# A change to a kernel

A Trainium2 kernel in raw Bass. Each change is traced through the code before it is run; then its result is given, and at the end why.

## The inputs

From the reference program:

~~~python
D_MODEL = 1024
BATCH = 1
SEQ = 256
DEPTH = 2
N_MIXERS = 2
N_MAMBA = (DEPTH + 1) // 2
N_MOBA = DEPTH // 2
SSM_EXPAND = 2
SSM_D_INNER = SSM_EXPAND * D_MODEL
SSM_HEAD_DIM = 64
SSM_HEADS = SSM_D_INNER // SSM_HEAD_DIM
SSM_GROUPS = 8
SSM_HEADS_PER_GROUP = SSM_HEADS // SSM_GROUPS
SSM_STATE = 128
SSM_CONV = 4
SSM_CHUNK = 256
SSM_CONV_DIM = SSM_D_INNER + 2 * SSM_GROUPS * SSM_STATE
SSM_IN_DIM = SSM_D_INNER + SSM_CONV_DIM + SSM_HEADS
ATTN_HEAD_DIM = 64
ATTN_HEADS = D_MODEL // ATTN_HEAD_DIM
MOBA_BLOCK = 256
MOBA_TOPK = 3
MOBA_Q_CHUNK = 16
ALIBI_MAX_BIAS = 8.0
D_FF = 2816
RMS_EPS = 1e-6
N_CONV_LAYERS = (DEPTH + N_MIXERS - 1) // N_MIXERS
N_NSA_LAYERS = DEPTH // N_MIXERS
CONV_WIDTH = 31
N_HEADS = 16
HEAD_DIM = 64
N_KV = 4
GROUP = N_HEADS // N_KV
ROT_DIM = HEAD_DIM // 4
ROPE_THETA = 500000.0
CMP_LEN = 32
CMP_STRIDE = 16
CMP_HIDDEN = 256
SEL_LEN = 64
SEL_TOPK = 16
WINDOW = 512
Q_BLOCK = 128
FFN_CONV_WIDTH = 3
EPS = 1e-6
PROJ_COLS = sum(PROJ_SIZES)
def setup_inputs(seed=0):
    out = dict(first_inputs(seed))
    for name, value in second_inputs(seed + 1).items():
        if name != "x":
            out[name + "_2"] = value
    return out
def setup_inputs(seed=0):
    import zlib
    import numpy as np
    out = dict(_drawn_inputs(seed))
    spreads = {}
    factors = {'ssm_conv_b': 6.036,
     'ssm_d': 4.882,
     'ssm_norm_w': 2.967,
     'conv_b_pw1_2': 3.838,
     'conv_ln_b_2': 4.021,
     'nsa_q_norm_2': 8.0,
     'nsa_kc_norm_2': 8.0,
     'nsa_ks_norm_2': 8.0,
     'nsa_kw_norm_2': 8.0,
     'nsa_pe_k_2': 8.0,
     'ffn_b_dw_2': 4.318}
    for name, (base, spread) in spreads.items():
        noise = np.random.default_rng([zlib.crc32(name.encode()), seed]).standard_normal(out[name].shape)
        drawn = base * np.exp(spread * noise) if base else spread * noise
        out[name] = __import__('jax').numpy.asarray(drawn.astype(out[name].dtype))
    for name, factor in factors.items():
        out[name] = (out[name] * factor).astype(out[name].dtype)
    return out
~~~

## The kernel

This version passes the check below. Parts that the changes do not touch are left out, as marked.

~~~python
from contextlib import ExitStack
import numpy as np
import concourse.bass as bass
from concourse import mybir
F32 = mybir.dt.float32
BF16 = mybir.dt.bfloat16
F32R = mybir.dt.float32r
ALU = mybir.AluOpType
ACT = mybir.ActivationFunctionType
AX_X = mybir.AxisListType.X
P = 128
L = 256
D = 1024
KD = D // P
FF = 2816
NF = FF // P
PAIRS = NF // 2
INNER = 2048
KI = INNER // P
SH = 32
# ... lines 21 to 23 left out
HD = 64
# ... lines 25 to 28 left out
SLOT = 2048
RING = 6
MRING = 3
GATE_SLOT = 8
MSLOTS = 12
# ... lines 34 to 39 stand in the diff
AT_SLOT = {}
SLOTS = 0
for _name, _n in LAYERS:
    AT_SLOT[_name] = SLOTS
# ... lines 44 to 47 left out
for _name, _n in [("norm_g", 6 * KD), ("mod_b", 6 * 24), ("conv_w", 4 * 32), ("conv_b", 32),
                  ("dt_bias", SH), ("a_log", SH), ("ssm_d", KI), ("ssm_norm", KI), ("final_g", KD),
# ... lines 50 to 102 left out
    def link(self, ins, behind=0):
# ... lines 104 to 106 left out
def build(nc, x_in, c_in, vec_in, small_in, con_in, mod_in, w_in, out):
    with ExitStack() as ctx:
        def sb(name, shape, dt=F32):
            return ctx.enter_context(nc.sbuf_tensor(name, shape, dt))
        def sem(name):
            return ctx.enter_context(nc.semaphore(name))
        ring = sb("ring", [P, RING, SLOT])
        mring = sb("mring", [P, MRING, 2, D])
# ... lines 115 to 129 left out
        cact = sb("cact", [P, D])
# ... lines 131 to 133 left out
        def part(at, *shape):
            n = int(np.prod(shape))
            assert at + n <= ARENA
            v = arena[:, at:at + n]
            if len(shape) == 2:
                return v.rearrange("p (a b) -> p a b", a=shape[0])
            if len(shape) == 3:
                return v.rearrange("p (a b c) -> p a b c", a=shape[0], b=shape[1])
            return v
        def rounded(name, at, *shape):
            assert at + int(np.prod(shape)) <= ARENA
            return nc.alloc_sbuf_tensor_at(name, [P, *shape], F32R, offset=arena_at + 4 * at)
        LS = L + 2
        act_buf = part(0, 2, L)
        hid_hi = rounded("hid_hi", 2 * L, 4, L)
        hid_lo = rounded("hid_lo", 6 * L + 160, 4, L)
        cp = part(10 * L + 160, 2, 2, LS)
        Hs_hi = rounded("Hs_hi", 32 * L, KD, LS)
        Hs_lo = nc.alloc_sbuf_tensor_at("Hs_lo", [P, KD, LS], F32R, offset=h_at)
        sqr = part(32 * L + KD * LS, 5, L)
        row = rstd[:, L:2 * L]
        H_lo = nc.alloc_sbuf_tensor_at("H_lo", [P, KD, L], F32R, offset=h_at)
        SPLIT_AT = [ARENA - 2 * SLOT * i for i in (1, 2, 3)]
        w_hi = [rounded(f"w_hi{i}", a, SLOT) for i, a in enumerate(SPLIT_AT)]
        w_lo = [rounded(f"w_lo{i}", a + SLOT, SLOT) for i, a in enumerate(SPLIT_AT)]
# ... lines 159 to 165 stand in the diff
        id_bf = nc.alloc_sbuf_tensor_at("id_bf", [P, P], BF16, offset=arena_at + 4 * (at + TRI + SH))
        mask_bf = nc.alloc_sbuf_tensor_at("mask_bf", [P, P], BF16, offset=arena_at + 4 * (at + TRI + 3 * SH))
        at += TRI + 5 * SH
# ... lines 169 to 174 left out
        H_hi_ssm = rounded("H_hi_ssm", at, KD, L)
        XT = part(at, 2, INNER)
        assert at + KD * L <= SPLIT_AT[1]
        dtw_hi = rounded("dtw_hi", 11200, KD, SH)
        dtw_lo = rounded("dtw_lo", 11456, KD, SH)
# ... lines 180 to 185 left out
        Q = part(0, KD, L)
        K = part(2048, KD, L)
        QR = part(2048, KD, L)
# ... lines 189 to 195 left out
        nmax = part(8192 + 4 * TRI, PBUF, 2, 2)
        psum_ = part(8192 + 4 * TRI + 4 * PBUF, PBUF, 2, 2)
        HR = nc.alloc_sbuf_tensor_at("HR", [P, KD * L + 2 * L], F32, offset=h_at)
# ... lines 199 to 205 stand in the diff
        KW = part(10642, 2, L)
        KC = part(11154, 2, L)
        VC = part(11666, 2, L)
# ... lines 209 to 229 left out
        row1 = part(5120, L)
        CV_hi = rounded("CV_hi", 0, KD, L)
        CV_lo = rounded("CV_lo", 5120 + L + 160, KD, L)
        tail3 = part(7424, 3, L)
        cg = sb("cg", [P, KD])
        fg2 = sb("fg2", [P, KD, 2])
        rt1 = sb("rt1", [P, 2])
# ... lines 237 to 247 stand in the diff
                DIAG[m, tap] = diag_home[h][:, i, :]
                if chunks and chunks[-1][:2] == [h, m] and chunks[-1][4] < 5:
                    chunks[-1][4] += 1
                else:
                    chunks.append([h, m, i, tap, 1])
        acc = ctx.enter_context(nc.psum_tensor("acc", [P, 4, 512], F32))
        gu = ctx.enter_context(nc.psum_tensor("gu", [P, 4, 512], F32))
        up, stat, misc = gu[:, 0:2, :], gu[:, 2, :], gu[:, 3, :]
        def acc_t(m):
            return acc[:, m // 2, (m % 2) * L:(m % 2 + 1) * L]
# ... lines 258 to 264 left out
        slot_landed = [sem(f"slot_landed{i}") for i in range(RING)]
        mod_landed = [sem(f"mod_landed{i}") for i in range(MRING)]
        late_landed = [sem(f"late_landed{i}") for i in range(MRING)]
# ... lines 268 to 284 left out
        spread_ready = sem("spread_ready")
# ... lines 286 to 315 left out
        y_free = sem("y_free")
# ... lines 317 to 336 left out
        factor_ready = sem("factor_ready")
        plain_ready = sem("plain_ready")
        glu_scaled = sem("glu_scaled")
        glu_ready = sem("glu_ready")
# ... lines 341 to 346 left out
        cvhi_ready = sem("cvhi_ready")
        cvlo_ready = sem("cvlo_ready")
        xr_ready = sem("xr_ready")
# ... lines 350 to 356 stand in the diff
            return s if s < 2 else None if (s - 2) % 3 == 2 else 2 + 2 * ((s - 2) // 3) + (s - 2) % 3
        ROUNDS = (PAIRS - 1) // 2
        TURN = {"ffn0": 0, "ssm": 0, "ffn1": 2, "ffn2": 2, "moba": 2, "ffn3": 0, "conf": 0, "cffn0": 0, "nsa": 1, "cffn1": 1}
        TURN_AT = {AT_SLOT[name]: turn for name, turn in TURN.items()}
        FFNS = ("ffn0", "ffn1", "ffn2", "ffn3", "cffn0", "cffn1")
        SQ_AT = dict(zip(FFNS, (0, 2 * KD, 3 * KD, 5 * KD, 8 * KD, 10 * KD + 7)))
        FREE_AT = dict(zip(FFNS, (0, NF + 24, 2 * NF + 24, 3 * NF + 36, 4 * NF + 36, 5 * NF + 46)))
        FOLDS = {"ffn0": 8, "ffn1": 36, "ffn2": 48}
        def slot_of(f):
            return f if f < 2 else 2 + 3 * ((f - 2) // 2) + f % 2
        def square_at(m):
            return m if m < 5 else m - 4
        def buffer_of(n0, s):
            if n0 == AT_SLOT["ssm"] and s < 24:
                return s % 2
            return (s + TURN_AT[n0]) % 3
# ... lines 373 to 377 left out
        def pairs_nsa():
            for j in range(KD):
                h = j // 4 * 8 + j % 4
                g = h // 4
                for b, (k, vc) in enumerate(((KS, 0), (KW, 256))):
# ... lines 383 to 385 left out
        def _(sp):
            sp.dma_start(cact[:, :], c_in).then_inc(c_landed, 16)
            sp.dma_start(vec[:, :], vec_in).then_inc(vec_landed, 16)
            def load_mod(n, m, wait):
                if wait is not None:
                    sp.wait_ge(mod_used, wait)
                sp.dma_start(mring[:, n % MRING, :, :], mod_in[m]).then_inc(mod_landed[n % MRING], 16)
            for n in range(MRING):
                load_mod(n, n, None)
            sp.dma_start(ring[:, 0, :], w_in[0]).then_inc(slot_landed[0], 16)
            for n in range(MRING, GATE_SLOT):
                load_mod(n, n, n - MRING + 1)
            sp.dma_start(X[:, :, :], x_in).then_inc(x_landed, 16)
            for j in range(1, RING):
                sp.dma_start(ring[:, j, :], w_in[j]).then_inc(slot_landed[j], 16)
# ... lines 401 to 403 left out
            with sp.Fori(1, SLOTS // RING) as it:
                for j in range(RING):
                    sp.wait_ge(slot_done, (it - 1) * RING + j + 1)
                    sp.dma_start(ring[:, j, :], w_in[it * RING + j]).then_inc(slot_landed[j], 16)
# ... lines 408 to 411 left out
        def _(pool):
            def load_mods(n0, n1):
                for n in range(n0, n1):
                    pool.wait_ge(mod_used, n - MRING + 1)
                    pool.dma_start(mring[:, n % MRING, :, :], mod_in[MOD_ORDER[n]]).then_inc(late_landed[n % MRING], 16)
            def attention(units, base, Pb, out=None):
                def low(j):
                    pool.wait_ge(ohi_ready, base["o"] + j + 1)
                    pool.tensor_tensor(O_lo[:, j, :], O[:, j, :], O_hi[:, j, :].bitcast(F32), ALU.subtract).then_inc(h_ready, 1)
                units = list(units)
                per = len(units) // KD
                for u in range(len(units) + 1):
                    if u < len(units):
                        b = u % PBUF
                        pool.wait_ge(norm_ready, base["u"] + u + 1)
                        for tt, (c0, c1) in enumerate(((0, P), (P, TRI))):
# ... lines 428 to 436 left out
            def ssm(n0):
# ... lines 438 to 442 left out
                load_mods(2 * MSLOTS + MRING, 2 * MSLOTS + 8 + MRING)
                for m in range(KI):
                    pool.wait_ge(y_free, m + 1)
# ... lines 446 to 454 left out
            def diagonals(h, m, i, tap, n):
                if (h, i) == (0, 0):
                    pool.wait_ge(mod_used, NMOD * MSLOTS)
# ... lines 458 to 461 left out
            def ffn(name):
                i = FFNS.index(name)
                for m in range(1, KD):
                    pool.wait_ge(sq_ready, SQ_AT[name] + m + 1)
# ... lines 466 to 473 stand in the diff
                        diagonals(*chunks[f - 2])
# ... lines 475 to 489 stand in the diff
            ffn("ffn2")
            load_mods(5 * MSLOTS + MRING, NMOD * MSLOTS)
            attention(pairs_moba(), UNITS["moba"], Pb_moba)
            ffn("ffn3")
            pool.wait_ge(cv_ready, KD)
            for m in range(KD):
                pool.tensor_tensor(X[:, m, :], X[:, m, :], row1, ALU.mult).then_inc(xr_ready, 1)
# ... lines 497 to 500 left out
        def _(pe):
            state = dict(h=0, free=0, sq=0, misc=0, split=0, hid=0, rcp=0, presum=0, conv=0)
            mm = pe.matmul
            def landed(n, it=0):
                pe.wait_ge(slot_landed[n % RING], 16 * (n // RING + 1) + it * 16)
                return ring[:, n % RING, :]
            def sum_tiles(src, n, presum=True):
# ... lines 508 to 510 left out
                for m in range(n):
# ... lines 512 to 516 left out
                    for tt in range(2):
                        ins = mm(stat[:, tt:tt + 1], src[:, m, tt * P:(tt + 1) * P], ones[:, 0:1],
# ... lines 519 to 521 left out
            def spread_root(bank=stat):
# ... lines 523 to 527 left out
                ins.then_inc(spread_ready, 1)
            def norm(presum=True):
                sum_tiles(H, KD, presum)
            def pair(n, bank, src, it=0, first=False, inc=True):
                w = landed(n, it)
                for k in range(KD):
                    if first:
                        state["h"] += 1
                        pe.wait_ge(h_ready, state["h"])
                    for e in range(2):
# ... lines 538 to 543 stand in the diff
                mm(dst, hi, x_lo, start=False, stop=False, skip_group_check=True)
                return mm(dst, lo, x_hi, start=False, stop=stop, skip_group_check=True)
            def ffn(name):
                f0, s0 = state["free"], state["split"]
                n0 = AT_SLOT[name]
                i = FFNS.index(name)
                width = L if name[0] == "c" else LS
                def gate_up(s, it=0):
# ... lines 552 to 555 left out
                    for k in range(KD):
                        if s == 0:
                            state["h"] += 1
                            pe.wait_ge(h_ready, state["h"])
                        if s == 1 and k == 5:
# ... lines 561 to 570 stand in the diff
                    pe.wait_ge(sq_added, 7 * (i + 1))
                    for tt in range(2):
                        ins = mm(acc[:, 3, tt:tt + 1], sqr[:, 0, tt * P:(tt + 1) * P], ones[:, 0:1], start=(tt == 0),
                                 stop=True, skip_group_check=True)
                    ins.then_inc(stat_ready, 1)
                def clear():
                    for b in range(4):
                        if b == 3:
                            pe.wait_ge(row_ready, i + 1)
                        mm(acc[:, b, :], zeros[:, 0:P], zeros[:, 0:1].to_broadcast([P, 512]), start=True, stop=True,
                           skip_group_check=True)
                def down(s, p, it=0, last=False):
                    pe.wait_ge(split_ready, s0 + s + 1 + it * 6)
                    pe.wait_ge(hid_ready, f0h + 2 * p + 2 + it * 4)
                    for m in range(KD):
                        for e in range(2):
                            h = (2 * p + e) % 4
                            ins = three(acc_t(m), buffer_of(n0, s), slice((e * KD + m) * P, (e * KD + m + 1) * P),
# ... lines 589 to 597 left out
                with pe.Fori(0, ROUNDS) as it:
# ... lines 599 to 606 left out
            def project_parts(n0, s0, x_hi, x_lo):
                for s in range(s0, s0 + 4):
                    state["split"] += 1
                    pe.wait_ge(split_ready, state["split"])
                    for k in range(KD):
# ... lines 612 to 614 left out
                        for e in range(2):
                            ins = three(acc[:, s - s0, e * L:(e + 1) * L], buffer_of(n0, s),
                                        slice(k * L + e * P, k * L + (e + 1) * P), x_hi[:, k, :], x_lo[:, k, :],
# ... lines 618 to 624 left out
            def ssm(n0):
# ... lines 626 to 642 left out
                for k in range(KD):
                    for tt in range(2):
                        dst, rows = misc[:, tt * SH:(tt + 1) * SH], slice(tt * P, (tt + 1) * P)
# ... lines 646 to 677 left out
                def y(j):
                    pe.wait_ge(w_ready, j + 1)
                    if j >= 2:
                        pe.wait_ge(y_free, j - 1)
                    dst = [up[e * HD:(e + 1) * HD, j % 2, 0:L] for e in range(2)]
# ... lines 683 to 714 left out
                for m in range(KD):
# ... lines 716 to 724 left out
                    if m == 0:
                        pe.wait_ge(sqz_added, KI - 1)
# ... lines 727 to 743 left out
            def attention(units, base, Pb, out=None):
# ... lines 745 to 747 left out
                for u in range(n + LAG + 1):
# ... lines 749 to 769 left out
                    if u >= LAG + 1:
# ... lines 771 to 775 left out
                        dst = [up[rows, a["tile"] % 2, 0:L] for e, rows in both]
# ... lines 777 to 791 left out
            def moba(n0):
                s0, f0 = state["split"], state["free"]
                for s in range(12):
# ... lines 795 to 797 left out
                    b = buffer_of(n0, s)
                    bank, hi, lo = up[:, (f0 + s) % 2, :], w_hi[b], w_lo[b]
                    for k in range(KD):
# ... lines 801 to 803 left out
                        for e in range(2):
                            for i, (w, x) in enumerate(((hi, H_hi_moba), (hi, H_lo), (lo, H_hi_moba))):
# ... lines 806 to 816 left out
                project_parts(n0, 12, O_hi, O_lo)
            def conformer(n0):
                s0 = state["split"]
                banks = (gu[:, 0, :], gu[:, 1, :], gu[:, 3, :], acc[:, 3, :])
                def sums():
                    state["sq"] += KD
                    for m in range(KD):
                        pe.wait_ge(sq_ready, state["sq"] - KD + m + 1)
                        for tt in range(2):
                            ins = mm(stat[:, 2 * tt:2 * tt + 2], early(m)[:, tt * P:(tt + 1) * P], fg2[:, m, :],
                                     start=(m == 0 and tt == 0), stop=(m == KD - 1), skip_group_check=True)
                    ins.then_inc(stat_ready, 1)
                def spread_both():
                    state["rcp"] += 1
                    pe.wait_ge(rcp_ready, state["rcp"])
                    for dst, r in ((stat[:, L:2 * L], rtok), (acc[:, 2, 0:L], rt1)):
                        for tt in range(2):
                            ins = mm(dst[:, tt * P:(tt + 1) * P], r[:, tt:tt + 1].to_broadcast([P, P]), ident,
                                     start=(tt == 0), stop=True, skip_group_check=True)
                    ins.then_inc(spread_ready, 1)
                for m in range(KD):
# ... lines 838 to 843 left out
                    for k in range(KD):
                        if m == 0:
                            state["h"] += 1
# ... lines 847 to 853 stand in the diff
                            if m in SPLIT_CONF:
                                ins = three(dst, buffer_of(n0, m), cols, Hs_hi[:, k, 0:L], Hs_lo[:, k, 0:L],
                                            start=(k == 0 and e == 0), stop=(k == KD - 1))
                            else:
                                ins = mm(dst, w[:, cols], early(k), start=(k == 0 and e == 0), stop=(k == KD - 1),
# ... lines 859 to 862 left out
                def taps(m, t0, t1):
                    for tap in range(t0, t1):
                        ins = mm(acc[:, 7 - m, 0:L], DIAG[m, tap], UP[:, m, tap:tap + L], start=(tap == 31 - DIAG_TAPS[m]),
                                 stop=(tap == 30), skip_group_check=True)
                    if t1 == 31:
                        ins.then_inc(diag_done, 1)
                def mean_of(m, first=False, last=False):
                    if m in CONV_DVE:
                        pe.wait_ge(conv_done, m + 1)
                    else:
                        pe.wait_ge(taken_ready, CONV_PE.index(m) + 1)
                    ins = mm(stat[:, 0:L], ones[:, :], CV[:, m, :], start=first, stop=last, skip_group_check=True)
                    if last:
                        ins.then_inc(mean_ready, 1)
# ... lines 877 to 891 stand in the diff
                mean_of(5, last=True)
                sum_tiles(H, KD)
                for j in range(4):
                    if 8 + j in SPLIT_CONF:
                        pe.wait_ge(split_ready, s0 + SPLIT_CONF.index(8 + j) + 1)
                    else:
                        w = landed(n0 + 8 + j)
                    for k in range(KD):
# ... lines 900 to 903 left out
                        for e in range(2):
                            dst, cols = acc[:, j, e * L:(e + 1) * L], slice(k * L + e * P, k * L + (e + 1) * P)
                            if 8 + j in SPLIT_CONF:
                                ins = three(dst, buffer_of(n0, 8 + j), cols, CV_hi[:, k, :], CV_lo[:, k, :],
                                            start=(k == 0 and e == 0), stop=(k == KD - 1))
                            else:
                                ins = mm(dst, w[:, cols], CV[:, k, :], start=(k == 0 and e == 0), stop=(k == KD - 1),
# ... lines 911 to 918 left out
            def nsa(n0):
                qk = [(0, Q), (2, Q), (4, Q), (6, Q), (0, KS), (0, KW)]
                f0 = state["free"]
                def rotate(j):
# ... lines 923 to 931 left out
                    for i in (2 * j, 2 * j + 1):
                        for tt in range(2):
                            c = 4 * i + 2 * tt
                            ins = mm(stat[:, c:c + 2], sq12[:, i, tt * P:(tt + 1) * P], cs("block", 0, P)[:, 0:P:HD],
# ... lines 936 to 938 left out
                def spread(j):
# ... lines 940 to 942 left out
                    for e in range(2):
                        for tt in range(2):
                            c = 8 * j + 4 * e + 2 * tt
                            ins = mm(acc[:, j % 4, e * L + tt * P:e * L + (tt + 1) * P],
# ... lines 947 to 1034 left out
            pe.wait_ge(mod_used, GATE_SLOT - 2)
# ... lines 1036 to 1052 left out
        def _(act):
            state = dict(x=0, h=0, xn=0, stat=0, free=0, hid=0, silu=0, dwc=0, misc=0, aux_v=0, mod=0, spread=0)
            order = Chain(act, s_done)
            def root(width, bank=stat):
                state["stat"] += 1
                state["spread"] += 1
                act.wait_ge(stat_ready, state["stat"])
# ... lines 1060 to 1085 left out
            def enter_ffn(name, scale, mod=False):
# ... lines 1087 to 1090 left out
                for m in range(0, KD, 2):
                    for j in (m, m + 1):
# ... lines 1093 to 1097 left out
                        act.activation(Hs_hi[:, j, 0:L], X[:, j, :], ACT.Copy, scale=scale(j)).then_inc(raw_ready, 1)
# ... lines 1099 to 1103 left out
            def high(n0, s, it=0, done=None):
                n = n0 + s
                if done is not None:
                    act.wait_ge(slot_done, done)
# ... lines 1108 to 1111 left out
                act.wait_ge(slot_landed[n % RING], 16 * (n // RING + 1) + it * 16)
                act.activation(w_hi[buffer_of(n0, s)][:, :], ring[:, n % RING, :], ACT.Copy).then_inc(hi_ready, 1)
            def ffn(n0, conv=False):
                width = L if conv else LS
                high(n0, 2)
                def after(s, it):
                    f = hidden_tile(s)
                    if f is not None:
# ... lines 1120 to 1123 left out
                        act.activation(c[:, :, 0:width], gu[:, 2 * (f % 2):2 * (f % 2) + 2, 0:width],
                                       ACT.Copy).then_inc(pair_free, 1)
# ... lines 1126 to 1129 left out
                    if s == 0:
                        act.wait_ge(spread_ready, state["spread"])
                        act.activation(row, acc[:, 3, L:2 * L], ACT.Copy).then_inc(row_ready, 1)
                    if f is not None:
# ... lines 1134 to 1144 left out
                        act.activation(hid_hi[:, f % 4, :], a, ACT.Copy).then_inc(hid_hi_ready, 1)
                for s in range(2):
                    after(s, 0)
                with act.Fori(0, ROUNDS - 1) as it:
                    for s in range(2, 8):
                        after(s, it)
                for s in range(2, 8):
                    after(s, ROUNDS - 1)
# ... lines 1153 to 1159 left out
            def ssm(n0):
# ... lines 1161 to 1178 left out
                for s in range(24):
# ... lines 1180 to 1193 left out
                    if s == RING:
                        act.wait_ge(misc_ready, 2)
                        act.activation(cum_r[:, :], misc[:, 2 * SH:2 * SH + TRI], ACT.Copy).then_inc(aux_s, 1)
                state["free"] += 24
# ... lines 1198 to 1203 stand in the diff
                for j in range(KI):
                    if j >= WBUF:
                        act.wait_ge(y_done, j - WBUF + 1)
                    for e in range(2):
                        h = 2 * j + e
                        act.wait_ge(bc_ready, h + 1)
                        act.activation(Wd[:, j % WBUF, e, 0:L], acc[:, h % 2, 0:L], ACT.Exp, bias=nacT[:, 0, h:h + 1])
                        act.activation(Wd[:, j % WBUF, e, L:TRI], acc[:, h % 2, L:TRI], ACT.Exp,
# ... lines 1212 to 1214 left out
                for m in range(KI - 4, KI):
                    high_z(m)
                act.wait_ge(y_done, KI)
# ... lines 1218 to 1222 left out
            def attention(units, base, Pb, out=None):
                n = len(list(units))
                per = n // KD
                def high_out(j):
                    act.wait_ge(o_taken, base["o"] + j + 1)
                    act.activation(O_hi[:, j, :], O[:, j, :], ACT.Copy).then_inc(ohi_ready, 1)
                for u in range(n + LAG):
                    if u >= LAG:
# ... lines 1231 to 1234 left out
                        act.activation(PT[:, t % 2, :, :], acc[:, 2:4, 0:TRI], ACT.Copy).then_inc(pt_ready, 1)
                    if u < n:
                        act.wait_ge(max_ready, base["u"] + u + 1)
                        b = u % PBUF
                        for e in range(2):
                            for tt, (c0, c1) in enumerate(((0, P), (P, TRI))):
# ... lines 1241 to 1250 left out
            def evacuate(n, dst, scale=1.0):
                act.wait_ge(slot_done, n + 1)
                act.activation(dst, up[:, state["free"] % 2, :].rearrange("p (a t) -> p a t", a=2), ACT.Copy,
                               scale=scale).then_inc(pair_free, 1)
                state["free"] += 1
            def moba(n0):
                dst = [(Q[:, 2 * j:2 * j + 2, :], HD ** -0.5) for j in range(4)]
                dst += [(K[:, 2 * j:2 * j + 2, :], 1.0) for j in range(4)]
                dst += [(V[:, :, j * L:(j + 1) * L], 1.0) for j in range(4)]
                high(n0, 2)
                for j in range(12):
                    high(n0, j + 3)
                    evacuate(n0 + j, *dst[j])
# ... lines 1264 to 1266 left out
            def enter_conf():
                act.wait_ge(gains_ready, 2)
                for m in range(0, KD, 2):
                    for j in (m, m + 1):
                        state["x"] += 1
                        act.wait_ge(x_ready, state["x"])
                        act.activation(Hs_hi[:, j, 0:L], X[:, j, :], ACT.Copy, scale=cg[:, j:j + 1]).then_inc(raw_ready, 1)
                    for j in (m, m + 1):
                        act.activation(early(j), X[:, j, :], ACT.Square).then_inc(sq_ready, 1)
            def conformer(n0):
                high(n0, 2)
                state["stat"] += 1
                act.wait_ge(stat_ready, state["stat"])
# ... lines 1280 to 1290 stand in the diff
                    act.activation(glu_in[:, 1, :], glu_in[:, 1, :], ACT.Sigmoid,
                                   bias=v1("b_pw1", KD + m)).then_inc(silu_ready, 1)
                high(n0, 10, done=n0 + 8)
                high(n0, 11, done=n0 + 8)
                for i, m in enumerate(CONV_PE):
                    act.wait_ge(diag_done, i + 2)
                    act.activation(CV[:, m, :], acc[:, 7 - m, 0:L], ACT.Identity, bias=v1("b_dw", m)).then_inc(taken_ready, 1)
# ... lines 1298 to 1306 left out
                for m in range(KD):
                    act.wait_ge(cv_ready, m + 1)
                    act.activation(CV_hi[:, m, :], CV[:, m, :], ACT.Copy).then_inc(cvhi_ready, 1)
                for m in range(KD):
                    act.wait_ge(xr_ready, m + 1)
                    act.activation(X[:, m, :], X[:, m, :], ACT.Copy, scale=v1("final_g", m)).then_inc(xf_ready, 1)
# ... lines 1313 to 1317 left out
            def nsa(n0):
# ... lines 1319 to 1322 left out
                dst = [Q[:, 2 * j:2 * j + 2, :] for j in range(4)] + [KS, KW, KC, VC]
                for j in range(8):
                    evacuate(n0 + j, dst[j])
                    if j < 6:
                        act.wait_ge(pair_free, state["free"])
                        act.activation(sq12[:, 2 * j:2 * j + 2, :], dst[j], ACT.Square).then_inc(sq_ready, 1)
                    if j == 6:
                        state["stat"] += 1
                        act.wait_ge(stat_ready, state["stat"])
                        act.activation(inv12, stat[:, 0:48], ACT.Sqrt, scale=1.0 / HD,
# ... lines 1333 to 1339 left out
                act.activation(hc, stat[:, 0:120], ACT.Silu).then_inc(h_ready, 1)
# ... lines 1341 to 1354 left out
            act.activation(cact[:, :], cact[:, :], ACT.Silu).then_inc(cact_ready, 1)
# ... lines 1356 to 1371 left out
            act.activation(dtw_hi[:, :, :], small[:, 0:KD * SH].rearrange("p (k n) -> p k n", k=KD),
                           ACT.Copy).then_inc(hi_ready, 1)
# ... lines 1374 to 1394 left out
        def _(dve):
# ... lines 1396 to 1405 left out
            def fold(m, i, it=0):
                n = MOD_ORDER.index(m * MSLOTS + i)
                early = len(range(n % MRING, GATE_SLOT, MRING))
                if n < GATE_SLOT:
                    dve.wait_ge(mod_landed[n % MRING], 16 * (n // MRING + 1))
                else:
                    dve.wait_ge(late_landed[n % MRING], 16 * (n // MRING + 1 - early) + it * 16)
                for e in range(2):
                    w = mring[:, n % MRING, e, :]
                    c = (m % 2) * 24 + 2 * i + e
                    total = modflat[:, c:c + 1] if isinstance(it, int) else modflat[:, bass.ds(it * (2 * MRING) + c, 1)]
                    ins = dve.scalar_tensor_tensor(out=w, in0=w, scalar=1.0, in1=cact[:, :], op0=ALU.mult, op1=ALU.mult,
                                                   accum_out=total)
                ins.then_inc(mod_used, 1)
# ... lines 1420 to 1429 left out
            def inverse_root():
# ... lines 1431 to 1434 left out
                dve.wait_ge(spread_ready, state["rcp"])
            def mod_vectors(mod, half, shifted=False):
# ... lines 1437 to 1439 left out
                else:
                    dve.wait_ge(mod_used, MSLOTS * (mod + 1))
# ... lines 1442 to 1463 left out
            def norm(mod=None, half=1.0, parts=False, gain=None, col=0, hi=None, then=None):
# ... lines 1465 to 1469 left out
                if not parts:
                    for m in range(KD):
                        dve.tensor_tensor(H[:, m, :], X[:, m, :], stat[:, L:2 * L], ALU.mult).then_inc(xn_ready, 1)
# ... lines 1473 to 1503 left out
            def update_ffn(n0, how, then=None, square=True, enter=None, scale=None):
                if n0 == 0:
                    dve.wait_ge(mod_used, 2 * MSLOTS)
# ... lines 1507 to 1546 left out
            def ffn(n0, i=None, then=None, mod=None, how=None, enter=None, scale=None):
                low(n0, 2)
                links = 0 if i is None else 8
                def after(s, it):
# ... lines 1551 to 1572 left out
                    if s + 3 + 6 * (it if isinstance(it, int) else 0) < FSLOTS:
                        low(n0, s + 3, it)
                    if f is not None:
                        dve.wait_ge(silu_ready, state["silu"] + f + 1 + it * 4)
                        if i is not None:
                            ins = dve.tensor_tensor(o, o, b, ALU.mult)
                        else:
                            ins = dve.scalar_tensor_tensor(out=o, in0=b, scalar=cp[:, f % 2, 1, L:L + 1], in1=o,
                                                           op0=ALU.add, op1=ALU.mult)
# ... lines 1582 to 1589 stand in the diff
                                          ALU.subtract).then_inc(hid_ready, 1)
                for s in range(2):
                    after(s, 0)
                before = order.n
                with dve.Fori(0, ROUNDS - 1) as it:
# ... lines 1595 to 1599 left out
                order.n, order.off = before + links * (ROUNDS - 1), 0
                for s in range(2, 8):
                    after(s, ROUNDS - 1)
# ... lines 1603 to 1610 left out
            def ssm(n0):
# ... lines 1612 to 1679 left out
                def skip(m):
# ... lines 1681 to 1683 left out
                    dve.scalar_tensor_tensor(out=Yt[:, m % YBUF, :], in0=XBC[:, m, :], scalar=v1("ssm_d", m),
                                             in1=up[:, m % 2, 0:L], op0=ALU.mult, op1=ALU.add).then_inc(y_free, 1)
# ... lines 1686 to 1709 left out
                dve.wait_ge(spread_ready, state["rcp"])
# ... lines 1711 to 1785 left out
            def conformer(n0):
# ... lines 1787 to 1792 left out
                dve.tensor_tensor(moment[:, :], moment[:, :], stat[:, 1:4:2], ALU.mult).then_inc(moment_ready, 1)
# ... lines 1794 to 1799 left out
                def scale_glu(m):
                    dve.wait_ge(slot_done, n0 + m + 1)
                    if m == 0:
                        dve.wait_ge(factor_ready, 1)
                    else:
                        dve.wait_ge(glu_ready, m)
                    dve.tensor_tensor(glu_in[:, :, :], banks[m % 4].rearrange("p (a t) -> p a t", a=2),
                                      row.unsqueeze(1).to_broadcast([P, 2, L]), ALU.mult).then_inc(glu_scaled, 1)
                def glu(m):
                    state["silu"] += 1
                    dve.wait_ge(silu_ready, state["silu"])
                    dve.scalar_tensor_tensor(out=UP[:, m, 30:30 + L], in0=glu_in[:, 0, :], scalar=v1("b_pw1", m),
                                             in1=glu_in[:, 1, :], op0=ALU.add, op1=ALU.mult).then_inc(glu_ready, 1)
# ... lines 1813 to 1815 left out
                done = 0
                for m in CONV_DVE:
                    own = 31 - DIAG_TAPS.get(m, 0)
                    for tap in range(own):
# ... lines 1820 to 1824 left out
                        if tap == 0:
                            dve.wait_ge(glu_ready, m + 1)
# ... lines 1827 to 1849 left out
                for m in range(KD):
                    dve.tensor_tensor(CV[:, m, :], CV[:, m, :], row, ALU.subtract).then_inc(aux_v, 1)
# ... lines 1852 to 1854 left out
                for m in range(KD):
                    dve.tensor_tensor(CV[:, m, :], CV[:, m, :], stat[:, L:2 * L], ALU.mult).then_inc(xn_ready, 1)
# ... lines 1857 to 1864 left out
            def nsa(n0):
# ... lines 1866 to 1876 left out
                for j in range(6):
                    v = Q[:, 2 * j:2 * j + 2, :] if j < 4 else (KS, KW)[j - 4]
                    dst = QR[:, 2 * j:2 * j + 2, :] if j < 4 else v
# ... lines 1880 to 1887 left out
                    dve.tensor_tensor(dst, dst, rot, ALU.add).then_inc(misc_used, 1)
# ... lines 1889 to 1999 left out
            dve.wait_ge(mod_used, GATE_SLOT)
# ... lines 2001 to 2028 left out
def kernel(x, c, norm_g, mod_w, mod_b, ffn_w_gate, ffn_w_up, ffn_w_down, ssm_w_in, ssm_conv_w, ssm_conv_b,
# ... lines 2030 to 2037 left out
    def cols(a):
# ... lines 2039 to 2064 left out
    def wide(w, width=L):
# ... lines 2066 to 2111 left out
~~~

## The check

Each version is built for the chip and then run in the instruction-level simulator with its race detector on. The run must end, and the outputs must be finite and agree with the reference within bounds. A version can fail by a data race, a semaphore race, a deadlock, NaN or inf, wrong values, a read of memory that it has not written, or a refusal by the build. The simulator fills memory that was never written with NaN and refuses most reads of bytes that still belong to an earlier tile. The race detector takes semaphore waits and drains, with what follows from them, as order. Queue order serves between TensorE's matmuls and transposes, except in the row-tile case below; on another engine it does not order a compute instruction's write after an earlier compute instruction's read, whatever the distance. It also counts as data races, when nothing orders them, two engines on one PSUM bank and 32-partition quadrant, reads included; two matmuls from different row tiles of one tiling mode into one bank and quadrant; and two Pool instructions in which different Q7 cores both read or both write the same 16 partitions, the cores being counted from each operand's start partition. A wait on an engine's compute instruction covers its earlier compute instructions. Most reads of SBUF or PSUM bytes last written under another tensor's name are refused, padding included.

## Change 1, to the kernel above

~~~diff
--- before.py
+++ after.py
@@ -34,6 +34,7 @@
 NMOD = 6
 MOD_ORDER = list(range(8)) + list(range(12, 24)) + list(range(8, 12)) + list(range(24, 72))
 FOLD_AT = (2, 4, 7)
+LAST_FOLDS = (2, 3, 4, 5)
 FSLOTS = 3 * PAIRS
 LAYERS = [("ffn0", FSLOTS), ("ssm", 24 + 8), ("ffn1", FSLOTS), ("ffn2", FSLOTS), ("moba", 12 + 4),
           ("ffn3", FSLOTS), ("conf", 8 + 4), ("cffn0", FSLOTS), ("nsa", 10 + 4 + 4), ("cffn1", FSLOTS)]
@@ -159,7 +160,7 @@
         Z = part(0, KI, L)
         XBC = part(KI * L, 2 * KI, L)
         Z_lo = rounded("Z_lo", 0, KI, L)
-        Z_hi = rounded("Z_hi", KI * L, KI, L)
+        Z_hi = rounded("Z_hi", KI * L + 160, KI, L)
         at = 3 * KI * L
         cum_r = rounded("cum_r", at, TRI)
         sel_r = rounded("sel_r", at + TRI, SH)
@@ -199,7 +200,7 @@
         Pb_moba = [HR[:, b * 2 * TRI:(b + 1) * 2 * TRI].rearrange("p (e t) -> p e t", e=2) for b in range(3)]
         Pb_moba.append(pairs_of(9800, 1)[:, 0])
         Pb_nsa = [pairs_of(0, 2)[:, b] for b in range(2)] + Pb_moba[0:2]
-        O_hi = rounded("O_hi", 2048, KD, L)
+        O_hi = rounded("O_hi", 2048 + 160, KD, L)
         O_lo = rounded("O_lo", 6144, KD, L)
         H_hi_moba = rounded("H_hi_moba", 6144, KD, L)
         KS = part(10130, 2, L)
@@ -237,11 +238,11 @@
         moment = sb("moment", [P, 2])
         def early(m):
             return sqr[:, m, :] if m < 5 else tail3[:, m - 5, :]
-        DIAG_TAPS = {5: 6, 6: 31, 7: 31}
+        DIAG_TAPS = {5: 8, 6: 31, 7: 31}
         diag_home = [mring.rearrange("p a b c -> p (a b c)").rearrange("p (n c) -> p n c", c=P),
-                     cact[:, :].rearrange("p (n c) -> p n c", c=P), part(5120 + L, 12, P)]
+                     cact[:, :].rearrange("p (n c) -> p n c", c=P), part(5120 + L, 14, P)]
         DIAG, chunks = {}, []
-        at_home = [(h, i) for h, n in ((0, 48), (1, 8), (2, 12)) for i in range(n)]
+        at_home = [(h, i) for h, n in ((0, 48), (1, 8), (2, 14)) for i in range(n)]
         for m, count in sorted(DIAG_TAPS.items(), reverse=True):
             for tap in range(31 - count, 31):
                 h, i = at_home.pop(0)
@@ -350,7 +351,7 @@
         xf_ready = sem("xf_ready")
         block = ctx.enter_context(nc.Block())
         CONV_DVE, CONV_PE = (0, 1, 2, 3, 4, 5), (6, 7)
-        SCALE_AT = (0, 3, 16, 33, 51, 69, 87, 105)
+        SCALE_AT = (0, 6, 19, 36, 53, 70, 87, 104)
         SPLIT_CONF = (0, 1, 2, 10, 11)
         PRE = 4
         def hidden_tile(s):
@@ -466,8 +467,13 @@
                     if m >= 2:
                         pool.wait_ge(sq_added, 7 * i + m - 1)
                     pool.tensor_tensor(sqr[:, 0, :], sqr[:, 0, :], sqr[:, square_at(m), :], ALU.add).then_inc(sq_added, 1)
+                if name == "ffn0":
+                    pool.wait_ge(slot_landed[1], 16)
+                    load_mods(GATE_SLOT, GATE_SLOT + MRING)
                 pool.wait_ge(row_ready, i + 1)
-                folded = [s + 6 * it for it in range(ROUNDS - 1) for s in FOLD_AT] if name in FOLDS else []
+                folded = [s + 2 + 6 * it for it in range(ROUNDS - 1) for s in FOLD_AT] if name in FOLDS else []
+                if name == "ffn0":
+                    folded += [s + 1 + 6 * (ROUNDS - 1) for s in LAST_FOLDS]
                 done = 0
                 for f in range(NF):
                     if name == "ffn3" and 2 <= f < 2 + len(chunks):
@@ -475,15 +481,12 @@
                     pool.wait_ge(pair_free, FREE_AT[name] + f + 1)
                     both = cp[:, f % 2, :, 0:L]
                     pool.tensor_tensor(both, both, row.unsqueeze(1).to_broadcast([P, 2, L]), ALU.mult).then_inc(scaled_ready, 1)
-                    while done < len(folded) and slot_of(f) >= folded[done] + 2:
+                    while done < len(folded) and slot_of(f) >= folded[done]:
                         n = FOLDS[name] + MRING + done
                         load_mods(n, n + 1)
                         done += 1
                 assert done == len(folded)
-            pool.wait_ge(slot_landed[1], 16)
-            load_mods(GATE_SLOT, GATE_SLOT + MRING)
             ffn("ffn0")
-            load_mods(2 * MSLOTS - 4 + MRING, 2 * MSLOTS + MRING)
             ssm(AT_SLOT["ssm"])
             load_mods(2 * MSLOTS + 8 + MRING, 3 * MSLOTS + MRING)
             ffn("ffn1")
@@ -538,6 +541,13 @@
                         ins = mm(bank[:, e * L:(e + 1) * L], w[:, k * L + e * P:k * L + (e + 1) * P], src[:, k, :],
                                  start=(k == 0 and e == 0), stop=(k == KD - 1), skip_group_check=True)
                 ins.then_inc(slot_done, 1)
+            def woven(dsts, w, cols, x_hi, x_lo, start, stop):
+                for i in range(3):
+                    for n, dst in enumerate(dsts):
+                        part = (w_lo if i == 2 else w_hi)[w][:, cols[n]]
+                        ins = mm(dst, part, x_lo if i == 1 else x_hi, start=start and i == 0, stop=stop and i == 2,
+                                 skip_group_check=True)
+                return ins
             def three(dst, w, cols, x_hi, x_lo, start, stop):
                 hi, lo = w_hi[w][:, cols], w_lo[w][:, cols]
                 mm(dst, hi, x_hi, start=start, stop=False, skip_group_check=True)
@@ -561,10 +571,9 @@
                             if name == "ffn0":
                                 pe.wait_ge(con_landed, 16)
                             spread_root(acc[:, 3, :])
-                        for e in range(2):
-                            ins = three(gu[:, 2 * (f % 2) + e, 0:width], buffer_of(n0, s),
-                                        slice(k * L + e * P, k * L + (e + 1) * P), Hs_hi[:, k, 0:width],
-                                        Hs_lo[:, k, 0:width], start=(k == 0), stop=(k == KD - 1))
+                        ins = woven([gu[:, 2 * (f % 2) + e, 0:width] for e in range(2)], buffer_of(n0, s),
+                                    [slice(k * L + e * P, k * L + (e + 1) * P) for e in range(2)],
+                                    Hs_hi[:, k, 0:width], Hs_lo[:, k, 0:width], start=(k == 0), stop=(k == KD - 1))
                     ins.then_inc(slot_done, 1)
                 def square_sums():
                     state["sq"] += KD
@@ -847,7 +856,7 @@
                             pe.wait_ge(h_ready, state["h"])
                         if m == 3:
                             pe.wait_ge(plain_ready, k + 1)
-                        if m == 1 and k == 5:
+                        if m == 1 and k == 3:
                             spread_both()
                         for e in range(2):
                             dst, cols = banks[m % 4][:, e * L:(e + 1) * L], slice(k * L + e * P, k * L + (e + 1) * P)
@@ -877,15 +886,15 @@
                 pe.wait_ge(diag_ready, len(chunks))
                 pe.wait_ge(factor_ready, 2)
                 pe.wait_ge(glu_ready, 6)
-                taps(5, 25, 31)
+                taps(5, 31 - DIAG_TAPS[5], 31)
+                pe.wait_ge(glu_ready, 7)
+                taps(6, 0, 31)
                 for m in range(3):
                     mean_of(m, first=(m == 0))
-                pe.wait_ge(glu_ready, 7)
-                taps(6, 0, 31)
-                mean_of(3)
                 pe.wait_ge(glu_ready, 8)
                 taps(7, 0, 20)
                 mean_of(6)
+                mean_of(3)
                 taps(7, 20, 31)
                 mean_of(4)
                 mean_of(7)
@@ -1198,6 +1207,8 @@
                 state["silu"] += 16
                 def high_z(m):
                     act.wait_ge(zg_ready, m + 1)
+                    if m + 1 < KI:
+                        act.wait_ge(y_free, m + 2)
                     act.activation(Z_hi[:, m, :], Z[:, m, :], ACT.Copy, scale=v1("ssm_norm", m)).then_inc(zhi_ready, 1)
                 act.wait_ge(misc_used, 2)
                 act.activation(rtok[:, :], ones[:, 0:2], ACT.Exp)
@@ -1280,11 +1291,12 @@
                 act.activation(rt1[:, :], stat[:, 0:4:2], ACT.Sqrt, scale=1.0 / D, bias=eps[:, 0:1]).then_inc(root_ready, 1)
                 act.wait_ge(moment_ready, 1)
                 act.activation(rtok[:, :], moment[:, :], ACT.Sqrt, scale=1.0 / D, bias=eps[:, 0:1]).then_inc(root_ready, 1)
-                state["spread"] += 1
-                act.wait_ge(spread_ready, state["spread"])
-                act.activation(row, stat[:, L:2 * L], ACT.Copy).then_inc(factor_ready, 1)
-                act.activation(row1, acc[:, 2, 0:L], ACT.Copy).then_inc(factor_ready, 1)
                 for m in range(KD):
+                    if m == 4:
+                        state["spread"] += 1
+                        act.wait_ge(spread_ready, state["spread"])
+                        act.activation(row, stat[:, L:2 * L], ACT.Copy).then_inc(factor_ready, 1)
+                        act.activation(row1, acc[:, 2, 0:L], ACT.Copy).then_inc(factor_ready, 1)
                     act.activation(early(m), X[:, m, :], ACT.Copy, scale=cg[:, m:m + 1]).then_inc(plain_ready, 1)
                 for m in range(KD):
                     act.wait_ge(glu_scaled, m + 1)
@@ -1582,8 +1594,8 @@
                         ins.then_inc(mul_ready, 1)
                     if mod is not None and s in FOLD_AT and not isinstance(it, int):
                         fold(mod, FOLD_AT.index(s), it)
-                    if n0 == 0 and isinstance(it, int) and it == ROUNDS - 1 and s >= 4:
-                        fold(0, GATE_SLOT + s - 4)
+                    if n0 == 0 and isinstance(it, int) and it == ROUNDS - 1 and s in LAST_FOLDS:
+                        fold(0, GATE_SLOT + LAST_FOLDS.index(s))
                     if f is not None:
                         dve.wait_ge(hid_hi_ready, state["hid"] + f + 1 + it * 4)
                         dve.tensor_tensor(hid_lo[:, f % 4, :], o, hid_hi[:, f % 4, :].bitcast(F32),
~~~

### Trace

1. Hunks, in order.
- `LAST_FOLDS = (2, 3, 4, 5)` is new.
- `Z_hi` moves from word 4096 to 4256, and `O_hi` from 2048 to 2208.
- `DIAG_TAPS[5]` goes 6 to 8, and the third diagonal home 12 to 14 tiles.
- `SCALE_AT` has new steps.
- Pool: `load_mods(8, 11)` moves into `ffn("ffn0")`, and the four last loads join `folded`.
- PE: `woven` replaces `three` in gate/up. `spread_both` moves from k=5 to k=3 of m=1. Taps and means are reordered (banks acc 0, 1, 2 and stat).
- ACT: `high_z` waits `y_free` m+2, and `row`/`row1` are filled at m=4 of the plain loop.
- DVE: the last-round folds move from s=4..7 to s=2..5.

2. `woven`: is any product lost or restarted? i=0 is hi·x_hi, i=1 hi·x_lo and i=2 lo·x_hi, the terms of `three`. The two dsts are `gu[:, 2*(f%2)+e]`, separate banks, so `start and i == 0` at k=0 clears only its own. `stop` falls on i=2 of k=7. The local `part` shadows the arena helper only inside `woven`. The returned matmul is the last, so `slot_done` covers both.

3. Pool loads in ffn0: do the numbers agree? ROUNDS is (11-1)//2 = 5, so 12 loop entries (4, 6, 9, ..., 22, 24, 27) and the extras 27, 28, 29, 30: 16 loads, n = 11..26. Before, these were 11..22 and 23..26. `slot_of(19)`=27, `slot_of(20)`=29, `slot_of(21)`=30, so `done` reaches 16 and the assert holds.

4. Can those loads and the folds block each other? Load n waits `mod_used` n-2.
- At f=19, n=22 waits 20 (the fold at slot 25) and n=23 waits 21 (the fold at slot 26, f=18, already scaled).
- At f=20, n=24 waits 22 (slot 27, f=19) and n=25 waits 23 (slot 28, a down slot).
- At f=21, n=26 waits 24 (slot 29, f=20, already scaled).

Folds n=20..23 run at slots 26..29. Their loads were issued at f=15, 17, 19 and 19. Each Pool wait follows the `scaled_ready` that the DVE needs, so there is no cycle. mring slot n%3 is free each time.

5. The moved `pool.wait_ge(slot_landed[1], 16)`: can the later DMA into slot 1 meet it first? That DMA follows `slot_done` 2, which needs PE to have seen the first landing. The first 16 increments therefore always precede the others. The loads then wait `mod_used` 6, 7, 8, which come from the SP-fed folds. Closed.

6. Diagonals: 48+8+14 = 70 = 8+31+31. m=7 gives 7 chunks, m=6 gives 4+2+2, and m=5 gives two (5 and 3): 17, as before, so f = 2..18 holds them. The third home is 5376..7168, below `tail3` at 7424. `row1` ends at 5376. `CV_lo` starts at 5536, overlapping as before and written later. Whether `glu_in` or another buffer lies in 6912..7168 stands in left-out lines. Taps 23..30 of m=5 start with `start=(tap == 23)`, and the DVE's `own` becomes 23.

7. Conformer order. ACT does plain 0..3, waits `spread_ready`, then writes `row` and `row1`. PE's `spread_both` in m=1 needs no `plain_ready`; the plain wait begins at m=3. So there is no cycle. `scale_glu(0)` still waits `factor_ready` 1, and PE waits `factor_ready` 2 before acc bank 2 and stat are rewritten. The taps fire `diag_done` in the order 5, 6, 7, which matches `diag_done, i + 2`. The means run 0, 1, 2, 6, 3, 4, 7, 5, with one start and one last. `SCALE_AT` 6, 19, 36, 53, 70 precede the tap-0 steps 31, 62, 93, 124, 155.

8. `O_hi` at 2208..4256: tile j covers the last 96 words of K[j] (or QR[j]) and the first 160 of the next. It is written after `o_taken` j+1. PE issues that output LAG+1 iterations after the scores, so by then the scores of the next pair have probably been issued; the value of LAG is left out. Tile 7 ends at 4256, below `O_lo` at 6144. What lies at 4096 is left out too. Nothing printed breaks.

9. `Z_hi` at 4256..8352, first its front side. Tile m covers the end of XBC[m] and the first 160 words of XBC[m+1]. `skip(m+1)` reads XBC[m+1] and increments `y_free` to m+2, which the new wait covers for m = 0..14. At m=15 the overlap is XBC[16], words 8192..8352, a group-input tile past the 16 value tiles, whose use precedes the y products. The front side closes.

10. The back side: who else writes 8192..8352? `Hs_hi = rounded("Hs_hi", 32 * L, KD, LS)` starts at word 32·256 = 8192, so tile 0 is 8192..8450. Before the change `Z_hi` ended at 4096+4096 = 8192 and the two only touched. Now Z_hi[:, 15, 96:256] and Hs_hi[:, 0, 0:160] are the same bytes.

11. When is each used? After ssm comes ffn1. `enter_ffn` writes `act.activation(Hs_hi[:, j, 0:L], X[:, j, :], ACT.Copy, scale=scale(j))` tile by tile, and its twin in `enter_conf` shows the gate: one `x_ready` per X tile. The output projection has 8 slots (`24 + 8`) of 2048 columns. That is 16 inner tiles of 128 columns, one slot per output tile, matching PE's `for m in range(KD)`. Each slot then reads all 16 `Z_hi` tiles, Z_hi[15] included, up to m=7.

12. Does anything printed hold ACT until m=7 is done? X[0] needs slot 24 and the spread root, which PE begins around m=0 (`if m == 0: pe.wait_ge(sqz_added, KI - 1)`). With three w buffers, ACT and DVE finish splitting slot 31 once slot 28 is done, leaving m=5..7 on PE. If X is then updated per tile, ACT can write Hs_hi[0] while PE still reads Z_hi[15]. The only waits added for the move are those on `y_free`, which concern XBC. The waits of the X update after ssm are left out, so a wait on all eight slots there would close this.

13. Weighing. Loads, folds, `woven` and the reordering close. The shifted end of `Z_hi` does not: a PE read and an ACT write of words 8192..8352 have no printed order, and the per-tile handoff makes their overlap likely. The engines are independent processors, as the Trainium skill's architecture page says, so only a semaphore could order them. A read after the overwrite would also cross tensor names, but the unordered pair is the likelier first report. The forecast is a data race, with the left-out update waits as the main reason for doubt.

Verdict before the run: it fails with a data race (chance of passing: 39 in 100).

### Result

The version read memory that it had not written, or went out of bounds.

~~~text
RuntimeError: Attempt to read data for sbuf tensor Z_hi_61 (id: 36) accessed memory that's potentially conflicting with
  - Hs_hi_51 (line 146, 
~~~

## Trying a fix

Steps 10 to 12 found it: the message's Z_hi read meets Hs_hi, and the shared words are 8192 to 8352. Z_hi must end by 8192. With 4096 words, that forces its start back to 4096; a wait in enter_ffn would rest on left-out split and update order.

~~~diff
--- before.py
+++ after.py
@@ -161,5 +161,5 @@
         XBC = part(KI * L, 2 * KI, L)
         Z_lo = rounded("Z_lo", 0, KI, L)
-        Z_hi = rounded("Z_hi", KI * L + 160, KI, L)
+        Z_hi = rounded("Z_hi", KI * L, KI, L)
         at = 3 * KI * L
         cum_r = rounded("cum_r", at, TRI)
~~~

Z_hi again fills 4096 to 8192 and only touches Hs_hi, so neither tensor can overwrite the other. The kept y_free waits only add order, and ACT evidently got past them. What remains is what the first fault may have hidden: O_hi at 2208 over left-out buffers, notably in nsa, and the third diagonal home reaching 7168. The conformer order looks sound by the printed waits, so a pass is more likely than not. Chance of passing: 71 in 100.

The patched version passed the check.

The pass confirms that ending `Z_hi` at 8192 cures the fault, on the simulator and not on a chip. It gives up the shift of `Z_hi`. "Z_hi must end by 8192" is too strong: ordering the later `Hs_hi` write would also serve, as the try allows. The `y_free` waits are now more order than the aligned tiles need and could go. `O_hi` at 2208 passed, though no run tested it alone.

## Why change 1 failed

The deciding rule is the check's own: most reads of bytes last written under another tensor's name are refused, this one of `Z_hi` included. Before the change, disjoint ranges protected the tile reads, since the two buffers only touched; no wait was needed between them. The added `y_free` waits concern XBC at the front of the shift and never ordered the next layer's write. On the likely order a chip would be harmed too: the matmul would take ffn1 activations for `Z_hi`.

The trace in hindsight. Steps 10 to 12 found the two tensors and the words they share; the message names no engine, so PE as reader and ACT as writer are inferred from the code, where the waits of the X update after ssm are left out. Step 13 went wrong: "the unordered pair is the likelier first report". It ranked the race report ahead of the ownership check without a printed reason, although step 12 already had PE reading tile 15 up to m=7 while X was likely handed over tile by tile.

Step 9 closed too easily: that the use of XBC[16] "precedes the y products" was asserted with no quoted line. No run reported anything about it, and in the patched version the overlap is gone, so the point is moot there.

Step 4 has one false number: load n=20 has the entry 22 in `folded`, and `slot_of(15)` is only 21, so it is issued at f=16 (slot 23), not f=15. That is still before its fold at slot 26, so the step's conclusion stands, and the patched version passed with these loads. The 16 loads, the 17 chunks and the 8192 to 8352 overlap recount correctly. The patched version showed no second fault.

To carry over. When a named buffer is shifted inside a shared arena, check both its new start and its new end against every buffer that may be written while it is still to be read, the next layer's included. Where the ranges overlap, the later write must be ordered after the last read. If the write comes first in the simulated run, the read under the old name can be refused; if the two are merely unordered, a data race can be reported. Either report shows the same fault.
